# A change to a kernel

A Trainium2 kernel in raw Bass. Each change is traced through the code before it is run; then its result is given, and at the end why.

## The inputs

From the reference program:

~~~python
D_MODEL = 1024
BATCH = 1
SEQ = 1024
DEPTH = 1
N_META = 16
RWKV_HEADS = 8
HEAD_SIZE = 64
RWKV_WIDTH = RWKV_HEADS * HEAD_SIZE
CONV_GROUPS = 8
CONV_WIDTH = D_MODEL // 2
CONV_K = 3
DECAY_LORA = 64
AAA_LORA = 64
GATE_LORA = 128
N_EXPERTS = 32
TOP_K = 4
D_FF = D_MODEL
SWIGLU_ALPHA = 1.702
SWIGLU_LIMIT = 7.0
MOE_BLOCK = 128
NORM_EPS = 1e-5
LNX_EPS = 64e-5
IN_COLS = 3 * RWKV_WIDTH + 3 * CONV_WIDTH + 2 * D_MODEL
kernel_name = "hybrid_rwkv7_shortconv_moe_block"
_drawn_inputs = setup_inputs
def setup_inputs(seed: int = 0) -> dict:
    key = jax.random.key(seed)
    ks = iter(jax.random.split(key, 48))
    f32 = jnp.float32
    R, C, D = RWKV_WIDTH, CONV_WIDTH, D_MODEL
    def nrm(shape, scale):
        return scale * jax.random.normal(next(ks), shape, f32)
    def uni(shape):
        return jax.random.uniform(next(ks), shape, f32, 0.2, 0.8)
    n = jnp.arange(R, dtype=f32) / (R - 1)
    w0_base = (-6.5 + 5.0 * n ** 0.85)[None, :]
    return {
        "x": nrm((BATCH, SEQ, D), 1.0),
        "meta_tokens": nrm((N_META, D), 1.0),
        "ln1_g": 1.0 + nrm((DEPTH, D), 0.01),
        "w_in": nrm((DEPTH, D, IN_COLS), D ** -0.5),
        "mu_r": uni((DEPTH, R)),
        "mu_k": uni((DEPTH, R)),
        "mu_v": uni((DEPTH, R)),
        "mu_w": uni((DEPTH, D)),
        "mu_a": uni((DEPTH, D)),
        "mu_g": uni((DEPTH, D)),
        "w0": w0_base + nrm((DEPTH, R), 0.1),
        "w_w1": nrm((DEPTH, D, DECAY_LORA), D ** -0.5),
        "w_w2": nrm((DEPTH, DECAY_LORA, R), 0.1 * DECAY_LORA ** -0.5),
        "a0": nrm((DEPTH, R), 0.1),
        "w_a1": nrm((DEPTH, D, AAA_LORA), D ** -0.5),
        "w_a2": nrm((DEPTH, AAA_LORA, R), AAA_LORA ** -0.5),
        "w_g1": nrm((DEPTH, D, GATE_LORA), D ** -0.5),
        "w_g2": nrm((DEPTH, GATE_LORA, R), GATE_LORA ** -0.5),
        "k_k": 0.85 + nrm((DEPTH, R), 0.05),
        "k_a": 1.0 + nrm((DEPTH, R), 0.05),
        "r_k": nrm((DEPTH, R), 0.1),
        "lnx_g": 1.0 + nrm((DEPTH, R), 0.01),
        "lnx_b": nrm((DEPTH, R), 0.01),
        "w_o_rwkv": nrm((DEPTH, R, D), R ** -0.5),
        "conv_w": nrm((DEPTH, CONV_K, C), CONV_K ** -0.5),
        "w_o_conv": nrm((DEPTH, C, D), C ** -0.5),
        "w_o": nrm((DEPTH, D, D), D ** -0.5),
        "ln2_g": 1.0 + nrm((DEPTH, D), 0.01),
        "w_router": nrm((DEPTH, D, N_EXPERTS), D ** -0.5),
        "b_router": nrm((DEPTH, N_EXPERTS), 0.01),
        "w_e_gate": nrm((DEPTH, N_EXPERTS, D, D_FF), D ** -0.5),
        "b_e_gate": nrm((DEPTH, N_EXPERTS, D_FF), 0.01),
        "w_e_up": nrm((DEPTH, N_EXPERTS, D, D_FF), D ** -0.5),
        "b_e_up": nrm((DEPTH, N_EXPERTS, D_FF), 0.01),
        "w_e_down": nrm((DEPTH, N_EXPERTS, D_FF, D), D_FF ** -0.5),
        "b_e_down": nrm((DEPTH, N_EXPERTS, D), 0.01),
        "lnf_g": 1.0 + nrm((D,), 0.01),
    }
def setup_inputs(seed=0):
    import zlib
    import numpy as np
    out = dict(_drawn_inputs(seed))
    spreads = {}
    factors = {'mu_w': 8.0,
     'w_w1': 6.143,
     'w_w2': 4.264,
     'lnx_g': 13.944,
     'lnx_b': 13.353,
     'b_e_gate': 23.103,
     'b_e_up': 29.151,
     'b_e_down': 53.166,
     'lnf_g': 154.469,
     'ln2_g': 3.18,
     'b_router': 2.936}
    for name, (base, spread) in spreads.items():
        noise = np.random.default_rng([zlib.crc32(name.encode()), seed]).standard_normal(out[name].shape)
        drawn = base * np.exp(spread * noise) if base else spread * noise
        out[name] = jnp.asarray(drawn.astype(out[name].dtype))
    for name, factor in factors.items():
        out[name] = (out[name] * factor).astype(out[name].dtype)
    return out
~~~

## The kernel

This version passes the check below. Parts that the changes do not touch are left out, as marked.

~~~python
from contextlib import ExitStack
import concourse.bass as bass
from concourse import mybir
class Plan:
    def __init__(self, nc, at):
        self.nc, self.at = nc, at
    def __call__(self, name, shape, dt=mybir.dt.float32):
        size = 4
        for n in shape[1:]:
            size *= n
        t = self.nc.alloc_sbuf_tensor_at(name, shape, dt, offset=self.at)
        self.at += (size + 31) // 32 * 32
        return t[(slice(None),) * len(shape)]
def mixing_program(nc, ctx, a, bank, keep, shared):
    f32 = mybir.dt.float32
    f32r = mybir.dt.float32r
    u32 = mybir.dt.uint32
    ALU = mybir.AluOpType
    ACT = mybir.ActivationFunctionType
    AX = mybir.AxisListType
    D = 1024
    META = 16
    TOK = 1040
    NT = 10
    TP = TOK // NT
# ... lines 26 to 31 left out
    NU = 2 * NT
# ... lines 33 to 37 left out
    def sem(name):
        return ctx.enter_context(nc.semaphore(name))
# ... lines 40 to 52 left out
    X = wk("X", [TP, NU, 128])
# ... lines 54 to 56 left out
    S = wk("S", [128, NT + 1, HS])
# ... lines 58 to 82 left out
    vrows = s0("vrows", [84, 128])
# ... lines 84 to 104 left out
    ring = com("ring", [128, 3, KT, 128])
# ... lines 106 to 132 left out
    shared.update(mT=mT, wo_t=wo_t, after_wo=wk.at + 4 * KT * D)
    VEC = {}
    at = 0
    for name, n in (('mu_w', 8), ('mu_a', 8), ('mu_g', 8), ('ln1_g', 8), ('mu_r', 4), ('mu_k', 4), ('mu_v', 4), ('w0', 4),
                    ('a0', 4), ('k_k', 4), ('k_a', 4), ('r_k', 4), ('lnx_g', 4), ('lnx_b', 4), ('conv_w', 12)):
        VEC[name] = at
# ... lines 139 to 148 left out
    PE_J += [('xa', g) for g in range(3)] + [('X', 0, b) for b in range(NB)]
    STEPS = [(l, b) for l in range(1, LEVELS) for b in range(NB)]
    for i in range(len(STEPS) + 2):
        if i < len(STEPS):
            PE_J.append(('P',) + STEPS[i])
        if 1 <= i <= len(STEPS):
            PE_J.append(('D',) + STEPS[i - 1])
        if i >= 2 and STEPS[i - 2][0] < LEVELS - 1:
            PE_J.append(('X',) + STEPS[i - 2])
# ... lines 158 to 168 left out
    DVE_J = (['k_d', 'k', 'kkr'] + [('cs', c) for c in range(NT)]
             + ['csx', 'km', 'kmod', 'nmax', 'nrec', 'kk', 'at', 'ba', 'bh', 'kh', 'pc', 'r_d', 'r', 'rkb', 'rt', 'v_d', 'v']
# ... lines 171 to 180 left out
    class Order:
        def __init__(self, sem, labels):
            self.sem, self.labels, self.next = sem, {x: i for i, x in enumerate(labels)}, 0
            assert len(self.labels) == len(labels)
        def done(self, eng, label, j, passed=None):
            eng.wait_ge(self.sem, j * len(self.labels) + self.labels[label] + 1)
            if passed is not None:
                eng.sem_inc(passed, 1)
        def mark(self, ins, label):
            assert self.labels[label] == self.next, label
# ... lines 191 to 196 left out
    vec_in = sem("vec_in")
# ... lines 198 to 225 left out
    pool_passed = sem("pool_passed")
# ... lines 227 to 239 left out
        return w[:, bass.ds(c0, n)].rearrange("(k p) c -> p k c", p=128)
    def x_tile(t):
        if t == 0:
# ... lines 243 to 256 stand in the diff
        sp.dma_start(lraw[:, :, 0:64], cols(a['w_w1'], 0, 64)).then_inc(lora_in, 16)
        sp.dma_start(lraw[:, :, 64:128], cols(a['w_a1'], 0, 64)).then_inc(lora_in, 16)
        sp.dma_start(lraw[:, :, 128:256], cols(a['w_g1'], 0, 128)).then_inc(lora_in, 16)
# ... lines 260 to 266 left out
        with sp.Fori(0, NJ - 1) as j:
            sp.wait_ge(k_ps, j * NCH + NCH)
            sp.sem_inc(sp_passed, 1)
# ... lines 270 to 278 left out
        with sp.Fori(0, NJ - 1) as j:
            for i in range(3):
                sp.wait_ge(conv_ps, j * 12 + 4 * i + 4)
                sp.sem_inc(sp_passed, 1)
                load(i, (j + 1) * 128 + RW * (3 + i))
        def load_gate(d, into, arrived, i):
            if i < 2:
                sp.dma_start(into[:, i, :, :], cols(w_in, d * 128 + 6 * RW + D * i)).then_inc(arrived[i], 16)
# ... lines 287 to 297 left out
        with sp.Fori(0, KT // 2 - 1) as dd:
            for s, (into, arrived) in enumerate(((ring, ring_in), (ring2, ring2_in))):
                sp.wait_ge(gate_ps, dd * 8 + 4 * s + 4)
                sp.sem_inc(sp_passed, 1)
# ... lines 302 to 310 left out
    def on_gpsimd(pool):
# ... lines 312 to 316 left out
        def select(out, op, base, pattern, cm, fill):
            step(nc.gpsimd.affine_select(out=out, in_=out, compare_op=op, fill=fill, base=base, pattern=pattern,
                                         channel_multiplier=cm))
# ... lines 320 to 328 left out
        for m in range(4):
            select(mask4[:, m, :], ALU.is_gt if m % 2 == 0 else ALU.is_ge, 0, [[1, TP]], -1, 0.0)
# ... lines 331 to 334 left out
        select(m0t, ALU.is_gt, 0, [[0, 64], [1, 2]], 0, 0.0)
        for l in range(1, LEVELS - 1):
# ... lines 337 to 341 left out
            select(v, ALU.is_gt, b, [[b, 128 // b], [0, b]], -1, 0.0)
            select(v, ALU.is_gt, h, [[0, 128 // b], [-1, b]], 0, 0.0)
        pool.wait_ge(vec_done, 1)
        pool.wait_ge(w2_in, 48)
        with pool.Fori(0, NJ) as j:
            pool.wait_ge(col_free, j + 1)
            pool.sem_inc(pool_passed, 1)
            pool_j.mark(nc.gpsimd.tensor_copy(vj[:, 0:10], vec[:, VEC['mu_r']:VEC['mu_r'] + 40].rearrange(
# ... lines 350 to 352 left out
            for b in range(NB):
                dve_j.done(pool, ('A', 4 * b + 3), j, pool_passed)
                part = slice(4 * b, 4 * b + 4)
                pool_j.mark(nc.gpsimd.tensor_tensor(Tm[:, part, :], AT[:, part, 0, :], m0t[:, 0:TP].unsqueeze(1).to_broadcast([TP, 4, TP]),
# ... lines 357 to 497 left out
    def on_vector(dve):
# ... lines 499 to 529 left out
        for m in range(2):
# ... lines 531 to 533 left out
            nc.vector.tensor_tensor(o1[:, m, :], o1[:, m, :], o2[:, m, 0:TOK], ALU.add).then_inc(lora_mix, 1)
# ... lines 535 to 542 left out
        with dve.Fori(0, NJ) as j:
# ... lines 544 to 554 left out
            dve_j.mark(nc.vector.tensor_scalar(kk[:, :], k_t[:, :], pj('k_k'), None, ALU.mult), 'kkr')
# ... lines 556 to 562 left out
            dve_j.mark(nc.vector.tensor_scalar(pb[:, 1, 2:], a_t[:, :], 1.0, pj('k_a'), ALU.subtract, ALU.mult), 'km')
# ... lines 564 to 613 left out
            for g in range(2):
                pe_j.done(dve, ('m', g), j)
                tt(('m', g), mxt[:, 5 * g:5 * g + 5, :], bank[2 + g][:, 0:5 * HS].rearrange("p (c n) -> p c n", n=HS),
                   id2.unsqueeze(1).to_broadcast([128, 5, HS]), ALU.add)
            for g in range(2):
                pe_j.done(dve, ('nn', g), j)
                tt(('nn', g), np_[:, 5 * g:5 * g + 5, :], bank[4 + g][:, 0:5 * HS].rearrange("p (c n) -> p c n", n=HS),
                   pc[:, 5 * g:5 * g + 5].unsqueeze(2).to_broadcast([128, 5, HS]), ALU.mult)
            dve_j.mark(nc.vector.memset(S[:, 0, :], 0.0), 'S0')
            dve_j.done(dve, ('nn', 0), j)
            dve_j.mark(nc.vector.tensor_copy(S[:, 1, :], np_[:, 0, :]), ('S', 0))
            for c in range(1, NT):
# ... lines 626 to 628 left out
                stt(('S', c), S[:, c + 1, :], bank[6][:, HS * (c % 2):HS * (c % 2 + 1)], pc[:, c:c + 1], np_[:, c, :], ALU.mult, ALU.add)
            for g in range(2):
                pe_j.done(dve, ('u', g), j)
                for h in range(2):
                    tt(('u', g, h), U.rearrange("p (c h) n -> p c h n", h=2)[:, 5 * g:5 * g + 5, h, :],
                       bank[2 + 2 * g + h][0:TP, 0:5 * HS].rearrange("p (c n) -> p c n", n=HS),
                       X.rearrange("p (c h) n -> p c h n", h=2)[:, 5 * g:5 * g + 5, h, HS:128], ALU.add)
# ... lines 636 to 638 left out
            for c in range(NCH):
                pe_j.done(dve, ('mean', c), j)
                stt(('yc', c), y_t[:, CH * c:CH * (c + 1)], bank[2 + c][:, 0:CH], -1.0 / HS, y_t[:, CH * c:CH * (c + 1)],
                    ALU.mult, ALU.add)
# ... lines 643 to 648 left out
            dve_j.mark(nc.vector.tensor_scalar(y_t[:, :], y_t[:, :], pj('lnx_g'), pj('lnx_b'), ALU.mult, ALU.add), 'yaff')
            dve_j.done(dve, 'yaff', j)
            tt('ysum', y_t[:, :], y_t[:, :], kk[:, :], ALU.add)
# ... lines 652 to 678 left out
        with dve.Fori(0, NJ) as j:
# ... lines 680 to 684 left out
            for w in range(3):
                scal = vec[:, VEC['conv_w'] + 4 * w:VEC['conv_w'] + 4 * w + 4][:, bass.ds(j, 1)]
                if w == 0:
                    ins = nc.vector.tensor_scalar(c1[:, :], cpb[:, 1, 0:TOK], scal, None, ALU.mult)
                else:
                    ins = nc.vector.scalar_tensor_tensor(out=c1[:, :], in0=cpb[:, 1, w:w + TOK], scalar=scal, in1=c1[:, :],
                                                         op0=ALU.mult, op1=ALU.add)
# ... lines 692 to 697 left out
        def gate_steps(dd, last):
            for s in range(2):
                for c in range(NCH):
# ... lines 701 to 706 left out
                    nc.vector.tensor_tensor(mT[:, bass.ds(2 * dd + s, 1), CH * c:CH * (c + 1)].rearrange("p a t -> p (a t)"),
                                            gt[:, b, 0, :], gt[:, b, 1, :], ALU.add).then_inc(gate_mul, 1)
# ... lines 709 to 712 left out
                            weights_lo(c - 1, dd * 2 + 3 * NJ + 2 + c)
        with dve.Fori(0, KT // 2 - 1) as dd:
            gate_steps(dd, False)
# ... lines 716 to 722 stand in the diff
            if t >= 2:
                pe.wait_ge(xnT_done, 2 * (t - 1))
            for k in range(KT):
# ... lines 726 to 754 left out
        with pe.Fori(0, NJ) as j:
# ... lines 756 to 806 left out
            def transpose_r(i, l, b):
# ... lines 808 to 811 left out
                pe_j.mark(ins, ('X', l, b))
# ... lines 813 to 965 left out
def experts_program(nc, ctx, a, bank, shared, out):
    f32 = mybir.dt.float32
    f32r = mybir.dt.float32r
    u32 = mybir.dt.uint32
    ALU = mybir.AluOpType
    ACT = mybir.ActivationFunctionType
    AX = mybir.AxisListType
    D = 1024
    META = 16
    TOK = 1040
    NT = 10
    TP = TOK // NT
    KT = D // 128
    E = 32
    TOPK = 4
# ... lines 981 to 983 left out
    ROWS = 128
    OV = 32
    WIDE = ROWS + OV
    MAXR = shared['rounds']
    SLOTS = shared['slots']
    MAXQ = 96
    assert MAXR < MAXQ
# ... lines 991 to 998 left out
    hn_d, h_d, slot_d, bias_d = shared['hn_d'], shared['h_d'], shared['slot_d'], shared['bias_d']
    def sem(name):
        return ctx.enter_context(nc.semaphore(name))
# ... lines 1002 to 1005 left out
    table = sb("table", [1, MAXQ + 1], u32)
    starts = sb("starts", [1, MAXQ + 1], u32)
    kind_row = sb("kind_row", [128, 3, ROWS], f32r)
    kind_ov = sb("kind_ov", [128, 3, OV])
# ... lines 1010 to 1015 stand in the diff
    g2_b = rt("g2_b", [TP, D])
    assert rt.at <= shared['after_wo'] - 4 * KT * D
    rt = Plan(nc, shared['after_wo'])
    bias_rows = rt("bias_rows", [E, 3, D])
    bias_hi = rt("bias_hi", [E, 3, D], f32r)
    bias_lo = rt("bias_lo", [E, 3, D], f32r)
    kind_f = rt("kind_f", [128, 3, ROWS])
# ... lines 1023 to 1027 left out
    top_i = rt("top_i", [TP, NT, 8], u32)
# ... lines 1029 to 1036 left out
    before = rt("before", [TP, NT + 1, E])
# ... lines 1038 to 1044 left out
    dest = rt("dest", [TP, NT * TOPK], u32)
    tok_gate = rt("tok_gate", [TP, NT * TOPK, 2], u32)
    no_slot = rt("no_slot", [99, ROWS, 2], u32)
# ... lines 1048 to 1053 stand in the diff
    single_end = rt("single_end", [TP, E])
    ended = rt("ended", [TP, 2, E])
    q_wide = rt("q_wide", [TP, 1])
# ... lines 1057 to 1064 left out
    assert rt.at <= 229344, rt.at
    raw_first = Plan(nc, raw_at)("raw_first", [128, 4, HK, HC])
    assert 4 * HK * HC <= KT * TOK
    ex = Plan(nc, sb.at)
    raw_rest = ex("raw_rest", [128, NRAW - 4, HK, HC])
    def raw_piece(j):
        s = j % NRAW
        return raw_first[:, s, :, :] if s < 4 else raw_rest[:, s - 4, :, :]
# ... lines 1073 to 1079 stand in the diff
    g_t = ex("g_t", [ROWS, HC])
    s_t = ex("s_t", [ROWS, HC])
    u_t = ex("u_t", [ROWS, HC])
    g_ov = ex("g_ov", [128, 128])
    s_ov = ex("s_ov", [128, 128])
    u_ov = ex("u_ov", [128, 128])
    a_hi = ex("a_hi", [128, KT, ROWS], f32r)
    a_lo = ex("a_lo", [128, KT, ROWS], f32r)
# ... lines 1088 to 1096 stand in the diff
    row_ov = ex("row_ov", [128, 2], u32)
    fin_junk = ex("fin_junk", [TP, D])
    gf_b = ex("gf_b", [TP, D])
    assert ex.at <= 229344, ex.at
# ... lines 1101 to 1104 left out
    pool_const = sem("pool_const")
# ... lines 1106 to 1130 left out
    bias_lo_done = sem("bias_lo_done")
    bias_out = sem("bias_out")
    kind_done = sem("kind_done")
# ... lines 1134 to 1147 left out
    alo_done = sem("alo_done")
    aov_done = sem("aov_done")
    y_read = sems("y_read", 2)
# ... lines 1151 to 1156 stand in the diff
    xT_ps = sems("xT_ps", 4)
    xhi_done = sems("xhi_done", 2)
    xlo_done = sems("xlo_done", 2)
    xov_done = sems("xov_done", 2)
    sp_passed = sem("sp_passed_e")
    pool_passed = sem("pool_passed_e")
    y_out = sems("y_out", 2)
    gf_in = sem("gf_in")
    fsq_done = sem("fsq_done")
    fstd_done = sem("fstd_done")
    frs_done = sem("frs_done")
# ... lines 1168 to 1174 stand in the diff
        if j < 8:
            return (w_gate, w_up)[j // 2 % 2], j % 2, j // 4
        return w_down, (j - 8) // 2, j % 2
    def on_sync(sp):
# ... lines 1179 to 1181 left out
        for t in range(NT):
            sp.wait_ge(hn_done, t + 1)
            sp.dma_start(hn_d[TP * t:TP * (t + 1), :], hn[:, t % 2, :]).then_inc(hn_out[t % 2], 16)
            sp.dma_start(h_d[TP * t:TP * (t + 1), :], h_all[:, t, :]).then_inc(h_out, 16)
            if t == 5:
                sp.wait_ge(bias_hi_done, 1)
                sp.dma_start(bias_rows_d[:, :, 0, :], bias_hi.bitcast(f32)).then_inc(bias_out, 16)
                sp.wait_ge(bias_lo_done, 1)
                sp.dma_start(bias_rows_d[:, :, 1, :], bias_lo.bitcast(f32)).then_inc(bias_out, 16)
        sp.wait_ge(table_done, 1)
        n_wide = sp.value_load(starts[0:1, MAXQ:MAXQ + 1], min_val=1, max_val=E)
# ... lines 1193 to 1195 left out
        sp.wait_ge(bias_out, 32)
        def load(e_reg, n, j, wide):
# ... lines 1198 to 1201 left out
            sp.sem_inc(sp_passed, 1)
# ... lines 1203 to 1211 left out
        for first, last, wide in ((0, n_wide, True), (n_wide, rounds, False)):
# ... lines 1213 to 1218 left out
        sp.wait_ge(y_out[0], rounds * 16 + 16)
        sp.sem_inc(sp_passed, 1)
        sp.wait_ge(y_out[1], n_wide * 32 + 32)
        sp.sem_inc(sp_passed, 1)
        for t in range(NT):
            sp.dma_start(h_all[:, t, :], h_d[TP * t:TP * (t + 1), :]).then_inc(tile_got[t], 16)
# ... lines 1225 to 1231 left out
        for s in range(NRAW):
            sp.wait_ge(raw_in[s], rounds * (16 * NPIECE // NRAW) + 16)
            sp.sem_inc(sp_passed, 1)
    def on_gpsimd(pool):
# ... lines 1236 to 1239 left out
        nc.gpsimd.memset(tri, 1.0).then_inc(pool_const, 1)
        pool.wait_ge(pool_const, 1)
        nc.gpsimd.affine_select(out=tri, in_=tri, compare_op=ALU.is_gt, fill=0.0, base=0,
                                pattern=[[1, TP]], channel_multiplier=-1).then_inc(pool_const, 1)
        nc.gpsimd.iota(iota_e, pattern=[[1, E]], base=0, channel_multiplier=0,
                       allow_small_or_imprecise_dtypes=True).then_inc(pool_const, 1)
        nc.gpsimd.iota(first_slot, pattern=[[SLOTS, E]], base=0, channel_multiplier=0,
# ... lines 1247 to 1268 stand in the diff
            for k in range(TOPK):
                a = t * TOPK + k
                nc.gpsimd.indirect_dma_start(out=slot_d, out_offset=bass.IndirectOffsetOnAxis(ap=dest[:, a:a + 1], axis=0),
                                             in_=tok_gate[:, a, :], in_offset=None).then_inc(scattered, 16)
        pool.wait_ge(table_done, 1)
        n_wide = pool.value_load(starts[0:1, MAXQ:MAXQ + 1], min_val=1, max_val=E)
        rounds = pool.value_load(table[0:1, MAXQ:MAXQ + 1], min_val=2, max_val=MAXR - 1)
# ... lines 1276 to 1293 stand in the diff
            if wide:
                for c in range(4):
                    pool.dma_start(next_ov[OV * c:OV * (c + 1), :], slot_d[bass.ds(start + ROWS, OV), :]).then_inc(idx_in[1], 16)
            pool.wait_ge(idx_in[0], r * 16 + 16)
            pool.sem_inc(pool_passed, 1)
            nc.gpsimd.indirect_dma_start(out=x_rows, out_offset=None, in_=hn_d,
                                         in_offset=bass.IndirectOffsetOnAxis(ap=next_t[:, 0:1], axis=0)).then_inc(rows_in[0], 16)
            if wide:
                pool.wait_ge(idx_in[1], r * 64 + 64)
                pool.sem_inc(pool_passed, 1)
                nc.gpsimd.indirect_dma_start(out=xo_rows[0:OV, :], out_offset=None, in_=hn_d,
                                             in_offset=bass.IndirectOffsetOnAxis(ap=next_ov[0:OV, 0:1], axis=0)
                                             ).then_inc(rows_in[1], 16)
        def get_biases(r):
# ... lines 1308 to 1313 stand in the diff
        for first, last, wide in ((0, n_wide, True), (n_wide, rounds, False)):
            with pool.Fori(first, last) as r:
# ... lines 1316 to 1328 stand in the diff
                    pool.wait_ge(slot_kept, r * 2 + 2)
                    pool.wait_ge(ov_rows, r * 2 + 2)
# ... lines 1331 to 1338 stand in the diff
                    pool.wait_ge(piece_used, r * NPIECE + 10 + NRING)
                pool.sem_inc(pool_passed, 1)
                get_biases(r + 1)
                pool.wait_ge(y_read[0], r * 2 + 4)
                pool.sem_inc(pool_passed, 1)
                nc.gpsimd.indirect_dma_start(out=h_d, out_offset=bass.IndirectOffsetOnAxis(ap=slot_t[:, 0:1], axis=0),
                                             in_=y_rows, in_offset=None, compute_op=ALU.add).then_inc(y_out[0], 16)
                if wide:
                    pool.wait_ge(y_read[1], r * 2 + 4)
                    pool.sem_inc(pool_passed, 1)
                    for n in range(2):
                        nc.gpsimd.indirect_dma_start(out=h_parts, out_offset=bass.IndirectOffsetOnAxis(ap=row_ov[:, n:n + 1], axis=0),
                                                     in_=yo_rows[:, n, :], in_offset=None, compute_op=ALU.add).then_inc(y_out[1], 16)
        pool.wait_ge(bias_got, rounds * 16 + 16)
        pool.wait_ge(rows_in[0], rounds * 16 + 16)
        pool.sem_inc(pool_passed, 1)
    def on_scalar(act):
        def gate_exp(u):
            act.wait_ge(gexp_in, u + 1)
            nc.scalar.activation(gates[:, u, :], gates[:, u, :], ACT.Exp).then_inc(gexp_done, 1)
        for t in range(NT + 1):
# ... lines 1360 to 1366 stand in the diff
                u = t - 1
                act.wait_ge(hnT_ps, u + 1)
# ... lines 1369 to 1374 left out
            if t < NT:
# ... lines 1376 to 1380 left out
                nc.scalar.activation(rstd[:, t:t + 1], ss[:, t:t + 1], ACT.Sqrt, bias=eps_t[0:TP, :], scale=1.0 / D
# ... lines 1382 to 1386 left out
        n_wide = act.value_load(starts[0:1, MAXQ:MAXQ + 1], min_val=1, max_val=E)
# ... lines 1388 to 1392 left out
        def x_hi_part(r, f, wide):
            act.wait_ge(xT_ps[f], r + 1)
# ... lines 1395 to 1397 left out
            else:
                nc.scalar.activation(x_ov[:, 4 * (f - 2):4 * (f - 2) + 4, :], tx[:, :, 0:OV], ACT.Copy).then_inc(xov_done[f - 2], 1)
# ... lines 1400 to 1411 left out
        for first, last, wide in ((0, n_wide, True), (n_wide, rounds, False)):
            with act.Fori(first, last) as r:
                for j in range(NPIECE):
# ... lines 1415 to 1420 left out
                    if j in (10, 11):
                        n = j - 10
                        if j == 10:
                            act.wait_ge(y_out[0], r * 16 + 16)
                            if wide:
                                act.wait_ge(y_out[1], r * 32 + 32)
                                act.wait_ge(slot_kept, r * 2 + 2)
                            else:
                                act.wait_ge(slot_kept, r + n_wide + 1)
                        act.wait_ge(piece_used, r * NPIECE + j + 1 + NRING)
                        nc.scalar.activation(y_rows[:, HC * n:HC * (n + 1)], y_ps[n][:, :], ACT.Copy,
                                             scale=slot_t[:, 1:2].bitcast(f32)).then_inc(y_read[0], 1)
                        if wide and j == 11:
                            act.wait_ge(ov_used, r * NPIECE + NPIECE)
                            for n in range(2):
                                nc.scalar.activation(yo_rows[:, n, :], ov_ps[n][:, 0:128], ACT.Copy,
                                                     scale=slot_ov[:, 1:2].bitcast(f32)).then_inc(y_read[1], 1)
# ... lines 1438 to 1461 left out
        for t in range(NT):
# ... lines 1463 to 1467 left out
            nc.scalar.activation(frs[:, t:t + 1], fss[:, t:t + 1], ACT.Sqrt, bias=eps_t[0:TP, :], scale=1.0 / D
                                 ).then_inc(fstd_done, 1)
    def on_vector(dve):
        steps = [0]
        def link(ins):
            steps[0] += 1
            ins.then_inc(route, 1)
            dve.wait_ge(route, steps[0])
# ... lines 1476 to 1480 left out
        def choose(u):
            dve.wait_ge(logit_ps, u + 1)
            nc.vector.tensor_tensor(lg[:, u % 2, :], bank[6 + u % 2][0:TP, 0:E], br_b, ALU.add).then_inc(lg_read, 1)
            dve.wait_ge(lg_read, u + 1)
            link(nc.vector.max(top_v[:, u, :], lg[:, u % 2, :]))
            link(nc.vector.max_index(top_i[:, u, :], top_v[:, u, :], lg[:, u % 2, :]))
# ... lines 1487 to 1493 stand in the diff
            nc.vector.tensor_tensor(before[:, u + 1, :], before[:, u, :], chosen[:, u, :], ALU.add).then_inc(chosen_done, 1)
            dve.wait_ge(chosen_done, u + 1)
        def place(u):
            dve.wait_ge(rank_ps, u + 1)
            nc.vector.tensor_tensor(rank[:, u % 2, :], bank[6 + u % 2][0:TP, E:2 * E], first_slot, ALU.add).then_inc(rank_read, 1)
            dve.wait_ge(rank_read, u + 1)
            link(nc.vector.tensor_tensor(slot_at[:, u % 2, :, :], onehot[:, u % 2, :, :],
                                         rank[:, u % 2, :].unsqueeze(1).to_broadcast([TP, TOPK, E]), ALU.mult))
            link(nc.vector.tensor_reduce(dest_f[:, u, :], slot_at[:, u % 2, :, :], axis=AX.X, op=ALU.add))
            nc.vector.tensor_copy(dest[:, TOPK * u:TOPK * (u + 1)], dest_f[:, u, :]).then_inc(dest_done, 1)
# ... lines 1504 to 1510 stand in the diff
        for t in range(NT):
            if t % 2 == 0:
                dve.wait_ge(h_in[t // 2], 48 if t == 0 else 32)
            for n in range(2):
                dve.wait_ge(wo_ps, 2 * t + n + 1)
                nc.vector.tensor_tensor(h_all[:, t, 512 * n:512 * (n + 1)], bank[2 * (t % 2) + n][0:TP, :],
                                        h_all[:, t, 512 * n:512 * (n + 1)], ALU.add).then_inc(wo_add, 1)
# ... lines 1518 to 1529 left out
            if t >= 2:
                place(t - 2)
# ... lines 1532 to 1547 stand in the diff
        link(nc.vector.memset(over, 1.0))
        link(nc.vector.tensor_tensor_scan(wide_end, over, wides, 0.0, ALU.mult, ALU.add))
        link(nc.vector.tensor_tensor_scan(single_end, over, singles, 0.0, ALU.mult, ALU.add))
        link(nc.vector.tensor_scalar(n_wide_f, wide_end[:, E - 1:E], 1.0, None, ALU.max))
        link(nc.vector.tensor_scalar(single_end, single_end, n_wide_f, None, ALU.add))
        link(nc.vector.tensor_scalar(total_f, n_wide_f, 1.0, None, ALU.add))
        link(nc.vector.tensor_tensor(total_f, total_f, single_end[:, E - 1:E], ALU.max))
        link(nc.vector.tensor_scalar(ended[:, 0, :], wide_end, iota_q, None, ALU.is_le))
        link(nc.vector.tensor_reduce(q_wide, ended[:, 0, :], axis=AX.X, op=ALU.add))
        link(nc.vector.tensor_scalar(ended[:, 1, :], single_end, iota_q, None, ALU.is_le))
        link(nc.vector.tensor_reduce(q_single, ended[:, 1, :], axis=AX.X, op=ALU.add))
        link(nc.vector.tensor_tensor(ended[:, 1, :], ended[:, 1, :], single_end, ALU.mult))
        link(nc.vector.tensor_reduce(q_first, ended[:, 1, :], axis=AX.X, op=ALU.max))
# ... lines 1561 to 1564 left out
        link(nc.vector.tensor_tensor(q_e, q_e, q_wide, ALU.add))
        link(nc.vector.tensor_tensor(q_start, iota_q, q_first, ALU.subtract))
        link(nc.vector.scalar_tensor_tensor(out=q_start, in0=q_start, scalar=float(ROWS), in1=q_kind, op0=ALU.mult, op1=ALU.mult))
        link(nc.vector.scalar_tensor_tensor(out=q_start, in0=q_e, scalar=float(SLOTS), in1=q_start, op0=ALU.mult, op1=ALU.add))
        link(nc.vector.tensor_scalar(q_out[:, 1:2], q_start, float(E * SLOTS), None, ALU.min))
        nc.vector.tensor_scalar(q_out[:, 0:1], q_e, float(E - 1), None, ALU.min).then_inc(q_done, 1)
# ... lines 1571 to 1576 left out
        n_wide = dve.value_load(starts[0:1, MAXQ:MAXQ + 1], min_val=1, max_val=E)
# ... lines 1578 to 1596 left out
        for first, last, wide in ((0, n_wide, True), (n_wide, rounds, False)):
# ... lines 1598 to 1600 left out
            with dve.Fori(first, last) as r:
                for j in range(NPIECE):
# ... lines 1603 to 1609 left out
                    if j in (3, 7):
# ... lines 1611 to 1616 left out
                        for t, (gp, up, g, s, u) in enumerate(tiles):
                            dve.wait_ge(gu_read[t], r * 4 + 2 * h + 4)
                            nc.vector.scalar_tensor_tensor(out=u, in0=u, scalar=1.0, in1=g, op0=ALU.add, op1=ALU.mult
# ... lines 1620 to 1646 left out
    def on_tensor(pe):
# ... lines 1648 to 1657 left out
        def rank_tile(u):
            pe.wait_ge(chosen_done, u + 1)
            if u == 0:
                pe.wait_ge(pool_const, 2)
# ... lines 1662 to 1700 left out
        n_wide = pe.value_load(starts[0:1, MAXQ:MAXQ + 1], min_val=1, max_val=E)
        rounds = pe.value_load(table[0:1, MAXQ:MAXQ + 1], min_val=2, max_val=MAXR - 1)
        pe.wait_ge(kind_done, 1)
        def x_part(r, f, wide):
# ... lines 1705 to 1712 left out
            ins.then_inc(xT_ps[f], 1)
# ... lines 1714 to 1745 left out
        for first, last, wide in ((0, n_wide, True), (n_wide, rounds, False)):
            with pe.Fori(first, last) as r:
# ... lines 1748 to 1780 left out
                for j in range(8, NPIECE):
# ... lines 1782 to 1791 left out
                    if j < 10:
                        pe.wait_ge(y_read[0], r * 2 + 1 + n)
                        nc.tensor.matmul(y_ps[n][:, :], kind_row[:, 2, :], bias_t[:, HC * n:HC * (n + 1)],
# ... lines 1795 to 1808 left out
            if wide:
                pe.wait_ge(aov_done, n_wide * 2 + 1)
                pe.wait_ge(y_read[1], n_wide * 2 + 2)
                for f in range(2):
                    pe.wait_ge(xov_done[f], n_wide + 1)
                pe.sem_inc(pe_passed, 1)
    return on_sync, on_gpsimd, on_scalar, on_vector, on_tensor
def program(nc, a, out):
    f32 = mybir.dt.float32
    u32 = mybir.dt.uint32
    TOK, D, E, TOPK, ROWS = 1040, 1024, 32, 4, 128
    TP, NT = 104, 10
    MAXR = (TOK * TOPK + E * (ROWS - 1)) // ROWS + 2
    with ExitStack() as ctx:
        bank = [ctx.enter_context(nc.psum_tensor(f"bank{i}", [128, 512], f32)) for i in range(8)]
        hn_d = nc.dram_tensor("hn_d", (TOK + ROWS, D), f32).ap()
        h_d = nc.dram_tensor("h_d", (TOK + ROWS, D), f32).ap()
        slots = (TOK + ROWS - 1) // ROWS * ROWS
        slot_d = nc.dram_tensor("slot_d", ((E + 1) * slots, 2), u32).ap()
        bias_d = nc.dram_tensor("bias_d", (E, 6, D), f32).ap()
        keep = Plan(nc, (nc.sbuf_base + 63) // 64 * 64)
        shared = dict(ident=keep("ident", [128, 128]), eps_t=keep("eps_t", [128, 1]))
        shared['start'] = keep.at + 256
        at_h = Plan(nc, shared['start'])
        shared['h_all'] = at_h("h_all", [TP, NT, D])
        shared['after_h'] = at_h.at
        shared['zero_out'] = ctx.enter_context(nc.semaphore("zero_out"))
        for name in ("wo_add", "gate_mul"):
            shared[name] = ctx.enter_context(nc.semaphore(name))
        shared["h_in"] = [ctx.enter_context(nc.semaphore(f"h_in{n}")) for n in range(NT // 2)]
        shared["wo_in"] = [ctx.enter_context(nc.semaphore(f"wo_in{n}")) for n in range(2)]
        empty_rows = [hn_d[TOK:TOK + ROWS, :]]
        shared.update(hn_d=hn_d, h_d=h_d, slot_d=slot_d, slots=slots, bias_d=bias_d, rounds=MAXR, empty_rows=empty_rows,
                      zeroed=16 * len(empty_rows))
        mixing = mixing_program(nc, ctx, a, bank, keep, shared)
        assert keep.at <= shared['start']
# ... lines 1845 to 1864 left out
            for part in (mixing, experts):
                part[4](pe)
# ... lines 1867 to 1872 stand in the diff
    from concourse import mybir as _mybir
# ... lines 1874 to 1881 stand in the diff
        ap = nc.dram_tensor(f"in_{name}", x.shape, _mybir.dt.from_np(x.dtype), kind="ExternalInput").ap()
        a[name] = ap if name in ('meta_tokens', 'lnf_g') else ap[0]
# ... lines 1884 to 1886 left out
    return r.results[0]["out_0"].reshape(1, 1024, 1024)
~~~

## The check

Each version is built for the chip and then run in the instruction-level simulator with its race detector on. The run must end, and the outputs must be finite and agree with the reference within bounds. A version can fail by a data race, a semaphore race, a deadlock, NaN or inf, wrong values, a read of memory that it has not written, or a refusal by the build. The simulator fills memory that was never written with NaN and refuses most reads of bytes that still belong to an earlier tile.

## Change 1, to the kernel above

~~~diff
--- before.py
+++ after.py
@@ -243,14 +243,10 @@
             return [((0, META), a['meta_tokens']), ((META, TP), a['x'][0:TP - META, :])]
         return [((0, TP), a['x'][TP * t - META:TP * (t + 1) - META, :])]
     def on_sync(sp):
+        sp.dma_start(vrows[:, :], a['vectors']).then_inc(vec_in, 16)
         for t in range(NT):
             for (p0, p1), src in x_tile(t):
                 sp.dma_start(x_in[p0:p1, t, :], src).then_inc(x_got[t], 16)
-        for name in ('mu_w', 'mu_a', 'mu_g', 'ln1_g', 'mu_r', 'mu_k', 'mu_v', 'w0', 'a0', 'k_k', 'k_a', 'r_k', 'lnx_g', 'lnx_b'):
-            n = a[name].shape[0] // 128
-            sp.dma_start(vrows[VEC[name]:VEC[name] + n, :], a[name].rearrange("(k p) -> k p", p=128)).then_inc(vec_in, 16)
-        sp.dma_start(vrows[VEC['conv_w']:VEC['conv_w'] + 12, :], a['conv_w'].rearrange("w (k p) -> (w k) p", p=128)
-                     ).then_inc(vec_in, 16)
         sp.wait_ge(dve_c, 6)
         for rows in shared['empty_rows']:
             sp.dma_start(rows, zero[0:rows.shape[0], 0:rows.shape[1]]).then_inc(zero_out, 16)
@@ -716,7 +712,7 @@
         gate_steps(KT // 2 - 1, True)
     def on_tensor(pe):
         pe.wait_ge(pool_c, 2)
-        pe.wait_ge(vec_in, 16 * 15)
+        pe.wait_ge(vec_in, 16)
         nc.tensor.transpose(bank[7][:, 0:84], vrows[:, :], ident[0:84, 0:84]).then_inc(vec_ps, 1)
         for t in range(NT):
             pe.wait_ge(xn_done, t + 1)
@@ -1010,6 +1006,7 @@
     fss = sb("fss", [TP, NT])
     frs = sb("frs", [TP, NT])
     dump = sb("dump_e", [128, 16])
+    LAST_COUNTS = (TOK - 1) // ROWS
     rt = Plan(nc, sb.at)
     hn = rt("hn", [TP, 2, D])
     junk = rt("junk_e", [TP, D])
@@ -1048,6 +1045,8 @@
     cnt = rt("cnt", [TP, E])
     over = rt("over", [TP, E])
     full = rt("full", [TP, E])
+    marks = rt("marks", [TP, E, LAST_COUNTS + 1])
+    passed = rt("passed", [TP, E, LAST_COUNTS + 1])
     wides = rt("wides", [TP, E])
     wide_end = rt("wide_end", [TP, E])
     singles = rt("singles", [TP, E])
@@ -1073,7 +1072,6 @@
     w_hi = ex("w_hi", [128, NRING, HK, HC], f32r)
     w_lo = ex("w_lo", [128, NRING, HK, HC], f32r)
     x_rows = ex("x_rows", [ROWS, D])
-    xo_rows = ex("xo_rows", [ROWS, D])
     x_hi = ex("x_hi", [128, KT, ROWS], f32r)
     x_lo = ex("x_lo", [128, KT, ROWS], f32r)
     x_ov = ex("x_ov", [128, KT, OV])
@@ -1088,9 +1086,13 @@
     a_ov = ex("a_ov", [128, KT, OV])
     y_rows = ex("y_rows", [ROWS, D])
     yo_rows = ex("yo_rows", [128, 2, 128])
+    xo_rows = ex("xo_rows", [ROWS, D])
+    assert ex.at - 4 * D >= rt.at
     bias_t = ex("bias_t", [128, D], f32r)
     next_t = ex("next_t", [ROWS, 2], u32)
     next_ov = ex("next_ov", [128, 2], u32)
+    mid_t = ex("mid_t", [ROWS, 2], u32)
+    mid_ov = ex("mid_ov", [128, 2], u32)
     slot_t = ex("slot_t", [ROWS, 2], u32)
     slot_ov = ex("slot_ov", [128, 2], u32)
     part_ov = ex("part_ov", [128, 2], u32)
@@ -1151,6 +1153,7 @@
     pe_passed = sem("pe_passed_e")
     idx_in = sems("idx_in", 2)
     slot_kept = sem("slot_kept")
+    mid_kept = sem("mid_kept")
     ov_rows = sem("ov_rows")
     rows_in = sems("rows_in", 2)
     pads_done = sem("pads_done")
@@ -1168,7 +1171,6 @@
     fin_done = sem("fin_done")
     out_done = sem("out_done")
     X_WIDE = (7, 8, 9, 10)
-    LAST_COUNTS = (TOK - 1) // ROWS
     def x_bank(f, wide):
         return ov_ps[0] if f == 1 and not wide else tx_ps
     def piece_of(j):
@@ -1247,22 +1249,34 @@
                        allow_small_or_imprecise_dtypes=True).then_inc(pool_const, 1)
         nc.gpsimd.iota(iota_q, pattern=[[0, 1]], base=0, channel_multiplier=1,
                        allow_small_or_imprecise_dtypes=True).then_inc(pool_const, 1)
+        nc.gpsimd.iota(marks, pattern=[[0, E], [ROWS, LAST_COUNTS + 1]], base=0, channel_multiplier=0,
+                       allow_small_or_imprecise_dtypes=True).then_inc(pool_const, 1)
         nc.gpsimd.memset(kind_f, 1.0).then_inc(pool_const, 1)
-        pool.wait_ge(pool_const, 6)
+        pool.wait_ge(pool_const, 7)
         nc.gpsimd.affine_select(out=kind_f, in_=kind_f, compare_op=ALU.is_ge, fill=0.0, base=0,
                                 pattern=[[-2, 3], [0, ROWS]], channel_multiplier=1).then_inc(pool_const, 1)
-        pool.wait_ge(pool_const, 7)
+        pool.wait_ge(pool_const, 8)
         nc.gpsimd.affine_select(out=kind_f, in_=kind_f, compare_op=ALU.is_ge, fill=0.0, base=1,
                                 pattern=[[2, 3], [0, ROWS]], channel_multiplier=-1).then_inc(pool_const, 1)
         nc.gpsimd.iota(no_slot, pattern=[[1, ROWS], [0, 2]], base=TOK, channel_multiplier=0).then_inc(pool_const, 1)
-        pool.wait_ge(pool_const, 9)
+        pool.wait_ge(pool_const, 10)
         nc.gpsimd.memset(no_slot[:, :, 1], 0).then_inc(pool_const, 1)
         nc.gpsimd.iota(tok_gate, pattern=[[TP, NT], [0, TOPK], [0, 2]], base=0, channel_multiplier=1).then_inc(pool_const, 1)
-        pool.wait_ge(pool_const, 10)
+        pool.wait_ge(pool_const, 11)
         rows = slot_d.rearrange("(n q s) a -> n q (s a)", q=99, s=ROWS)
         for n in range((E + 1) * SLOTS // ROWS // 99):
             pool.dma_start(rows[n], no_slot.rearrange("q s a -> q (s a)")).then_inc(no_slot_out, 16)
         pool.wait_ge(no_slot_out, 16 * ((E + 1) * SLOTS // ROWS // 99))
+        nc.gpsimd.memset(xo_rows, 0.0).then_inc(pads_done, 1)
+        nc.gpsimd.memset(bias_t.bitcast(f32), 0.0).then_inc(pads_done, 1)
+        nc.gpsimd.iota(part_ov, pattern=[[4, 2]], base=0, channel_multiplier=0).then_inc(pads_done, 1)
+        pool.wait_ge(pads_done, 3)
+        for c in range(1, 4):
+            nc.gpsimd.iota(part_ov[OV * c:OV * (c + 1), :], pattern=[[4, 2]], base=c, channel_multiplier=0).then_inc(pads_done, 1)
+        pool.wait_ge(pads_done, 6)
+        pool.dma_start(h_d[TOK:TOK + 64, :], xo_rows[OV:OV + 64, :]).then_inc(y_out[0], 16)
+        for n in range(2):
+            pool.dma_start(h_d[TOK + 64 + OV * n:TOK + 64 + OV * (n + 1), :], xo_rows[96:128, :]).then_inc(y_out[1], 16)
         for t in range(NT):
             pool.wait_ge(dest_done, t + 1)
             pool.wait_ge(gate_done, t + 1)
@@ -1276,18 +1290,6 @@
         pool.wait_ge(scattered, 16 * NT * TOPK)
         pool.wait_ge(hn_out[0], 16 * (NT // 2))
         pool.wait_ge(hn_out[1], 16 * (NT // 2))
-        pool.wait_ge(bias_out, 32)
-        pool.wait_ge(kind_done, 2)
-        nc.gpsimd.memset(xo_rows, 0.0).then_inc(pads_done, 1)
-        nc.gpsimd.memset(bias_t.bitcast(f32), 0.0).then_inc(pads_done, 1)
-        nc.gpsimd.iota(part_ov, pattern=[[4, 2]], base=0, channel_multiplier=0).then_inc(pads_done, 1)
-        pool.wait_ge(pads_done, 3)
-        for c in range(1, 4):
-            nc.gpsimd.iota(part_ov[OV * c:OV * (c + 1), :], pattern=[[4, 2]], base=c, channel_multiplier=0).then_inc(pads_done, 1)
-        pool.wait_ge(pads_done, 6)
-        pool.dma_start(h_d[TOK:TOK + 64, :], xo_rows[OV:OV + 64, :]).then_inc(y_out[0], 16)
-        for n in range(2):
-            pool.dma_start(h_d[TOK + 64 + OV * n:TOK + 64 + OV * (n + 1), :], xo_rows[96:128, :]).then_inc(y_out[1], 16)
         def gather(r, wide):
             start = pool.value_load(starts[0:1, bass.ds(r, 1)], min_val=0, max_val=E * SLOTS)
             pool.dma_start(next_t, slot_d[bass.ds(start, ROWS), :]).then_inc(idx_in[0], 16)
@@ -1308,6 +1310,7 @@
             e = pool.value_load(table[0:1, bass.ds(r, 1)], min_val=0, max_val=E - 1)
             pool.dma_start(bias_t[0:6, :], bias_d[bass.ds(e, 1), :, :].rearrange("a n c -> (a n) c")).then_inc(bias_got, 16)
         h_parts = h_d.rearrange("t (m x) -> (t m) x", x=128)
+        pool.wait_ge(bias_out, 32)
         gather(0, True)
         get_biases(0)
         pool.wait_ge(h_out, 16 * NT)
@@ -1316,13 +1319,23 @@
                 pool.wait_ge(rows_in[0], r * 16 + 16)
                 if wide:
                     pool.wait_ge(rows_in[1], r * 16 + 16)
+                pool.sem_inc(pool_passed, 1)
+                nc.gpsimd.tensor_copy(mid_t, next_t).then_inc(mid_kept, 1)
+                if wide:
+                    nc.gpsimd.tensor_copy(mid_ov, next_ov).then_inc(mid_kept, 1)
+                    pool.wait_ge(mid_kept, r * 2 + 2)
+                else:
+                    pool.wait_ge(mid_kept, r + n_wide + 1)
+                pool.sem_inc(pool_passed, 1)
+                pool.wait_ge(xT_ps[3 if wide else 1], r + 1)
+                gather(r + 1, wide)
                 pool.wait_ge(y_out[0], r * 16 + 16)
                 pool.wait_ge(y_out[1], r * 32 + 32 if wide else n_wide * 32 + 32)
                 pool.sem_inc(pool_passed, 1)
-                nc.gpsimd.tensor_copy(slot_t, next_t).then_inc(slot_kept, 1)
+                nc.gpsimd.tensor_copy(slot_t, mid_t).then_inc(slot_kept, 1)
                 if wide:
-                    nc.gpsimd.tensor_copy(slot_ov, next_ov).then_inc(slot_kept, 1)
-                    nc.gpsimd.tensor_scalar(row_ov, next_ov[:, 0:1].to_broadcast([128, 2]), 8.0, None, ALU.mult).then_inc(ov_rows, 1)
+                    nc.gpsimd.tensor_copy(slot_ov, mid_ov).then_inc(slot_kept, 1)
+                    nc.gpsimd.tensor_scalar(row_ov, mid_ov[:, 0:1].to_broadcast([128, 2]), 8.0, None, ALU.mult).then_inc(ov_rows, 1)
                     pool.wait_ge(ov_rows, r * 2 + 1)
                     pool.sem_inc(pool_passed, 1)
                     nc.gpsimd.tensor_tensor(row_ov, row_ov, part_ov, ALU.add).then_inc(ov_rows, 1)
@@ -1331,8 +1344,6 @@
                 else:
                     pool.wait_ge(slot_kept, r + n_wide + 1)
                 pool.sem_inc(pool_passed, 1)
-                pool.wait_ge(xT_ps[3 if wide else 1], r + 1)
-                gather(r + 1, wide)
                 if wide:
                     pool.wait_ge(ov_used, r * NPIECE + 10)
                 else:
@@ -1360,7 +1371,7 @@
             if t == 3:
                 act.wait_ge(bias_in, 48)
                 nc.scalar.activation(bias_hi, bias_rows, ACT.Copy).then_inc(bias_hi_done, 1)
-                act.wait_ge(pool_const, 8)
+                act.wait_ge(pool_const, 9)
                 nc.scalar.activation(kind_row, kind_f, ACT.Copy).then_inc(kind_done, 1)
                 nc.scalar.activation(kind_ov, kind_f[:, :, 0:OV], ACT.Copy).then_inc(kind_done, 1)
             if t >= 1:
@@ -1487,7 +1498,7 @@
             nc.vector.tensor_tensor(gates[:, u, :], top_v[:, u, 0:TOPK], top_v[:, u, 0:1].to_broadcast([TP, TOPK]),
                                     ALU.subtract).then_inc(gexp_in, 1)
             link(nc.vector.tensor_copy(top_f[:, u, :], top_i[:, u, 0:TOPK]))
-            dve.wait_ge(pool_const, 5)
+            dve.wait_ge(pool_const, 6)
             link(nc.vector.tensor_tensor(onehot[:, u % 2, :, :], iota_e.unsqueeze(1).to_broadcast([TP, TOPK, E]),
                                          top_f[:, u, :].unsqueeze(2).to_broadcast([TP, TOPK, E]), ALU.is_equal))
             link(nc.vector.tensor_reduce(chosen[:, u, :], onehot[:, u % 2, :, :].rearrange("p k e -> p e k"), axis=AX.X, op=ALU.add))
@@ -1504,7 +1515,7 @@
             dve.wait_ge(gexp_done, u + 1)
             link(nc.vector.tensor_reduce(gsum[:, u:u + 1], gates[:, u, :], axis=AX.X, op=ALU.add))
             link(nc.vector.reciprocal(gsum[:, u:u + 1], gsum[:, u:u + 1]))
-            dve.wait_ge(pool_const, 11)
+            dve.wait_ge(pool_const, 12)
             nc.vector.tensor_scalar(tok_gate[:, TOPK * u:TOPK * (u + 1), 1].bitcast(f32), gates[:, u, :], gsum[:, u:u + 1], None,
                                     ALU.mult).then_inc(gate_done, 1)
         link(nc.vector.memset(before[:, 0, :], 0.0))
@@ -1532,16 +1543,13 @@
             if t == 4:
                 dve.wait_ge(bias_hi_done, 1)
                 nc.vector.tensor_tensor(bias_lo, bias_rows, bias_hi.bitcast(f32), ALU.subtract).then_inc(bias_lo_done, 1)
+        place(NT - 2)
         choose(NT - 1)
-        place(NT - 2)
         place(NT - 1)
         dve.wait_ge(rank_ps, NT + 1)
         link(nc.vector.tensor_copy(cnt, bank[0][0:TP, 0:E]))
-        link(nc.vector.tensor_scalar(full, cnt, 0.5, None, ALU.is_gt))
-        link(nc.vector.scalar_tensor_tensor(out=full, in0=cnt, scalar=float(ROWS), in1=full, op0=ALU.is_gt, op1=ALU.add))
-        for m in range(2, LAST_COUNTS + 1):
-            link(nc.vector.scalar_tensor_tensor(out=full, in0=cnt, scalar=float(m * ROWS), in1=full,
-                                                op0=ALU.is_gt, op1=ALU.add))
+        link(nc.vector.tensor_tensor(passed, cnt.unsqueeze(2).to_broadcast([TP, E, LAST_COUNTS + 1]), marks, ALU.is_gt))
+        link(nc.vector.tensor_reduce(full, passed, axis=AX.X, op=ALU.add))
         link(nc.vector.tensor_scalar(over, cnt, float(ROWS), None, ALU.is_gt))
         link(nc.vector.scalar_tensor_tensor(out=wides, in0=cnt, scalar=float(WIDE) + 0.5, in1=over, op0=ALU.is_lt, op1=ALU.mult))
         link(nc.vector.scalar_tensor_tensor(out=singles, in0=wides, scalar=-2.0, in1=full, op0=ALU.mult, op1=ALU.add))
@@ -1867,6 +1875,7 @@
 _INS = ['x', 'meta_tokens', 'ln1_g', 'w_in', 'mu_r', 'mu_k', 'mu_v', 'mu_w', 'mu_a', 'mu_g', 'w0', 'w_w1', 'w_w2', 'a0', 'w_a1', 'w_a2',
         'w_g1', 'w_g2', 'k_k', 'k_a', 'r_k', 'lnx_g', 'lnx_b', 'w_o_rwkv', 'conv_w', 'w_o_conv', 'w_o', 'ln2_g', 'w_router', 'b_router',
         'w_e_gate', 'b_e_gate', 'w_e_up', 'b_e_up', 'w_e_down', 'b_e_down', 'lnf_g']
+_VECTORS = ['mu_w', 'mu_a', 'mu_g', 'ln1_g', 'mu_r', 'mu_k', 'mu_v', 'w0', 'a0', 'k_k', 'k_a', 'r_k', 'lnx_g', 'lnx_b', 'conv_w']
 def kernel(**inputs):
     import numpy as _np
     import concourse.bacc as _bacc
@@ -1874,8 +1883,10 @@
     from concourse.bass_utils import run_bass_kernel_spmd as _run
     nc = _bacc.Bacc("TRN2", target_bir_lowering=False, num_devices=1)
     arrays, a = {}, {}
-    for name in _INS:
-        x = _np.ascontiguousarray(inputs[name])
+    laid_out = {name: inputs[name] for name in _INS if name not in _VECTORS}
+    laid_out['vectors'] = _np.concatenate([_np.asarray(inputs[name]).reshape(-1, 128) for name in _VECTORS])[None]
+    for name, x in laid_out.items():
+        x = _np.ascontiguousarray(x)
         if name in ('w_e_gate', 'w_e_up', 'w_e_down'):
             x = _np.ascontiguousarray(x.reshape(1, 32, 2, 4, 128, 2, 512).transpose(0, 1, 2, 5, 4, 3, 6)).reshape(1, 32, 2, 2, 128, 2048)
         arrays[f"in_{name}"] = x
~~~

### Trace

1. Hunks in the diff's order.
- `on_sync`, mixing: fifteen small loads into `vrows` become one load of `a['vectors']`, with `vec_in` 16.
- `on_tensor`, mixing: the wait on `vec_in` goes from 240 to 16.
- Experts allocation: `LAST_COUNTS` moves up. `marks` and `passed` join `rt`. `xo_rows` moves behind `yo_rows` with a new assert. `mid_t` and `mid_ov` are added.
- Semaphore `mid_kept` is added.
- Pool constants: one iota into `marks`. Later `pool_const` thresholds rise by one.
- The pad memsets, `part_ov` and the `h_d` pad DMAs move ahead of the scatter loop. The wait on `kind_done` goes and the wait on `bias_out` moves.
- Pool round loop: `next_t`/`next_ov` pass through `mid_t`/`mid_ov`. `gather(r + 1)` runs before the `y_out` waits.
- ACT and DVE thresholds become 9, 6 and 12.
- DVE: `place(NT-2)` precedes `choose(NT-1)`. The counting chain becomes a compare and a reduce.
- Host: `_VECTORS` are concatenated.

2. Vector rows. Does the single load give the same layout? The list has four names of 8 rows (32), ten of 4 rows (40, total 72) and `conv_w` of 12, total 84. That is `vrows` [84, 128], in the order of the `VEC` loop. `conv_w` of shape (1, 3, 512) reshaped to (-1, 128) puts block k of tap w at row 4w+k, which is the old `(w k) p`. `[None]` gives (1, 84, 128), and `ap[0]` strips it. One DMA adds 16 and PE waits for 16. The printed lines make no other use of the removed names in `a`.

3. `pool_const` recounted. tri memset 1, select 2, `iota_e` 3, `first_slot` 4, `iota_q` 5, `marks` 6, `kind_f` memset 7. The wait for 7 precedes select 8, the wait for 8 precedes select 9, and `no_slot` iota is 10. The wait for 10 precedes its memset at 11, and `tok_gate` is 12. The row DMAs wait for 11. ACT reads `kind_f` after 9, both selects included. DVE waits 6 in `choose`, which includes `marks`, and 12 before writing `tok_gate`. PE waits 2 for `tri`. Can another increment meet a threshold early? All come from one engine, whose queue the Trainium skill's PSUM page calls strict FIFO. Each printed threshold names the same instruction as before, except the one in `choose`, which named `iota_q` and now names `marks`.

4. Counting. `LAST_COUNTS` = 1039 // 128 = 8, so `marks` is [104, 32, 9], holding 0, 128, ..., 1024. The old chain tested `> 0.5`, `> 128` and m = 2..8. Counts are whole numbers, so `> 0` equals `> 0.5`. Count 129 gives 2, count 1040 gives 9, count 0 gives 0. Shapes: `cnt.unsqueeze(2).to_broadcast` is [104, 32, 9], and the reduce over the last axis yields [104, 32]. All are f32 in SBUF with starts at partition 0. `link` waits after each, so `passed` is visible to the reduce. `marks` was written under its own name before `choose(0)` passed.

5. Order of `place(8)` and `choose(9)`. Could DVE wait for something that only `choose(9)` releases? `place(8)` needs `rank_ps` 9. `rank_tile(8)` waits `chosen_done` 9, from `choose(8)`, the ninth choose. It also needs `gexp_done` 9, and ACT's `gate_exp(8)` waits `gexp_in` 9, again from `choose(8)`. PE's order around tile 9 is left out, but `choose(9)` itself waits on `logit_ps` 10, which no later DVE work supplies. Buffers: `place(8)` uses bank 6, `rank[0]` and `onehot[0]`. `choose(9)` uses bank 7, `lg[1]` and `onehot[1]`, last read by `place(7)`. No cycle and no overwrite appears.

6. Space and placement of the early pads. Which bytes do the early memsets hit? `xo_rows` takes 4096 bytes, and `assert ex.at - 4 * D >= rt.at` stands just behind it, so its start is at or above the end of `rt`. `bias_t` and `part_ov` lie higher still. Routing scratch (`bias_rows`, `tok_gate`, `dest`, `kind_f`) is therefore not under them. `marks` and `passed` add 2 × 1152 bytes and the mid tiles 2 × 32. Totals cannot be formed, as sizes are left out. The earliest pool waits against the mixing stage are left out too (just before `memset(tri, 1.0)`). The memsets come after them and after the wait on `no_slot_out`.

7. Pads in detail. `pads_done` reaches 3 before the `part_ov` partition iotas at 32, 64 and 96, and 6 before the DMAs. The DMAs read `xo_rows` rows 32 to 127, whereas gathers write rows 0 to 31 only, so the DMAs may still run during a gather. They write `h_d` rows 1040 to 1167. SP writes rows 0 to 1039. `y_out` becomes 16 and 32, as before. Scatter-add in round 0 comes after the `y_out` waits and after `h_out`.

8. Dropped `kind_done` wait. May `gather(0)` into `x_rows` overlap `kind_f` while ACT still reads it? ACT reads `kind_f` at t = 3. The pool waits `gate_done` 10, which follows `gexp_done` 10, from `gate_exp(9)`, later on ACT. ACT is strict FIFO, so the two copies are finished. The `bias_hi`/`bias_lo` DMAs still need `bias_out` 32, and that wait stands directly before `gather(0, True)`. `hn_out` and `scattered` are kept. Buffers from `x_hi` to `yo_rows` move down 4096 bytes; `x_hi` is filled only from rows gathered after these waits.

9. Pool loop, r = 0 wide. `rows_in` 16 and 16 mean the indirect DMAs have finished reading `next_t` and `next_ov`. Copies go to `mid_t` and `mid_ov`, with `mid_kept` waited at 2. Then `xT_ps[3]` ≥ 1: PE has transposed both row tiles. `gather(1)` overwrites `next_t`, `next_ov`, `x_rows` and `xo_rows[0:32]`. The copies out are complete, so the write is ordered. `idx_in[0]` is waited at 32 and `idx_in[1]` at 128. Next `y_out` 16 and 32, then `slot_t`, `slot_ov` and `row_ov` from the mid tiles, waited at `slot_kept` 2 and `ov_rows` 2.

10. Middle and boundary trips. With n_wide = 3, r = 2: `mid_kept` ≥ 6, then `gather(3, True)` as before. At r = 3, single: `mid_kept` ≥ 3+3+1 = 7, matching 6+1; `xT_ps[1]` ≥ 4. At the last trip `gather(rounds)` is drained by the closing `rows_in[0]` wait at rounds*16+16. Is `mid_t` rewritten while `slot_t` copies it? The previous trip waited `slot_kept`, so no. `mid_ov` also feeds `row_ov`, whose first write was waited by `ov_rows`.

11. Does moving `gather` forward close a cycle? At trip r it needs `xT_ps` for round r, made by PE from rows gathered in trip r-1, with no need of `slot_kept` r. ACT's piece 10 needs `slot_kept` r and `y_out` of r-1. The pool supplies the first after `y_out` r-1, whose scatter it issued in the previous trip. Old `slot_t` readers are done: the ACT scaling by `y_read` and the scatter by `y_out`. No cycle.

12. Weighing. No fault follows from printed lines. The riskiest new access is the early memset of `xo_rows` and `bias_t`, closed against `rt` by the assert, with the mixing-side wait unseen. Next is the early overwrite of `next_t`, closed by `mid_kept`. What remains is that assert or the space limit, and unseen early waits. The forecast is a pass.

Verdict before the run: it passes the check (chance of passing: 84 in 100).

### Result

The version passed the check. It also gave the right result on a Trainium2 chip.

## Why change 1 passed

A near version failed with a data race:

~~~text
RaceCondition: Single-core race (core 0)
WRITE(x_rows_188) without proper synchronization with prior op READ(bias_lo_138) that updates bias_out to 32, but this WRITE only waited on bias_out >= 0. Both are SDMA packets (numbered per (queue, engine) ring, over the whole run, in the order their producers registered them): prior is packets on HWDGE queue of SP (qSPDynamicHW) engines 0,1,2,3,4,5,6,7,8,9,10,11,12,13,14,15 (#104 on engine 0); current is packets on SWDGE queue 0 (qPoolDynamic) engines 0,1,2,3,4,5,6,7,8,9,10,11,12,13,14,15 (#54 on engine 0): different DMA queues, and nothing but a waited semaphore orders packets across queues [cut]
[cut]
~~~

From that version to this one:

~~~diff
--- before.py
+++ after.py
@@ -1311,6 +1311,6 @@
             pool.dma_start(bias_t[0:6, :], bias_d[bass.ds(e, 1), :, :].rearrange("a n c -> (a n) c")).then_inc(bias_got, 16)
         h_parts = h_d.rearrange("t (m x) -> (t m) x", x=128)
+        pool.wait_ge(bias_out, 32)
         gather(0, True)
-        pool.wait_ge(bias_out, 32)
         get_biases(0)
         pool.wait_ge(h_out, 16 * NT)
~~~

The easiest place to break was the first gather. `x_rows` is laid out by `ex = Plan(nc, sb.at)`, in the same region as the routing scratch planned from `rt`. The message's pair implies that it overlaps `bias_lo`, or part of it. SP's two DMAs to `bias_rows_d` read `bias_hi` and `bias_lo` and bring `bias_out` to 32. `gather(0, True)` writes `x_rows` from the Pool queue.

The change removes the early `pool.wait_ge(bias_out, 32)` along with the pad block and puts it back directly before `gather(0, True)`. In the near version it stood one line later, before `get_biases(0)`. That still ordered the read of `bias_d` but not the write of `x_rows`. The message names exactly that pair: `bias_lo_138` read on qSPDynamicHW, `x_rows_188` written on qPoolDynamic, with `bias_out >= 0` waited.

The rule, in both the message and the Trainium skill's DMA page, is that a waited completion semaphore orders DMAs on different queues.

The pads may run before this wait because `assert ex.at - 4 * D >= rt.at` puts `xo_rows`, and everything after it, past all `rt` scratch. The dropped `kind_done` wait is covered by `gate_done`, which follows the last `gate_exp` on ACT's strict FIFO.

The trace in hindsight. The forecast was right. Step 8 decided it: "that wait stands directly before `gather(0, True)`", which is the one line the near version had elsewhere. The step did not spell out that `x_rows` overlaps `bias_lo`; the message supplies that pair. Step 12 ranked the early memset as riskiest, closed by the assert. Recounted: 84 vector rows, `pool_const` 12, 2 × 1152 bytes for `marks` and `passed`, `mid_kept` 7 at r = 3 with n_wide 3. Step 5 rested partly on PE's left-out order and step 6 on left-out mixing waits and sizes. The simulator pass settles these for the checker, including the space limit; the correct chip result shows no harm in that run.

To carry over. When a DMA completion wait is moved later, check every write that reuses the bytes the DMA reads, as well as the reader of what it wrote. Put the wait before the first such write that nothing else orders after the DMA.
